# A change to a kernel

A Trainium2 kernel in raw Bass. Each change is traced through the code before it is run; then its result is given, and at the end why.

## The inputs

From the reference program:

~~~python
D_MODEL = 1024
BATCH = 1
SEQ = 1024
DEPTH = 2
DEC_BATCH = 8
DEC_SEQ = 8
PAST_LEN = 8192
PAGE_SIZE = 128
N_BRANCH = 4
D_BRANCH = D_MODEL // N_BRANCH
N_GROUPS = 4
GROUP_DIM = D_BRANCH // N_GROUPS
CONV_A_W = 3
CONV_B_W = 31
POOL_WINDOWS = (2, 4, 8, 16)
POOL_MAX = 16
CHUNK = 128
D_PLE = 256
D_FF = 2816
N_EXPERTS = 8
TOP_K = 2
D_FF_EXPERT = 3584
N_DENSE = (DEPTH + 1) // 2
N_MOE = DEPTH // 2
EPS = 1e-6
OFF_A_H = 0
OFF_A_B = OFF_A_H + D_BRANCH
OFF_A_C = OFF_A_B + D_BRANCH
OFF_CF_A = OFF_A_C + D_BRANCH
OFF_CF_B = OFF_CF_A + D_BRANCH
OFF_POOL = OFF_CF_B + D_BRANCH
OFF_U = OFF_POOL + D_BRANCH
OFF_V = OFF_U + D_BRANCH
OFF_GATE = OFF_V + D_BRANCH
IN_COLS = OFF_GATE + N_BRANCH * D_MODEL
kernel_name = 'gated_conv_pool_sgu_hybrid_step'
~~~

The reference program's inputs, by name, type and shape:

~~~text
x_prompt: float32 [1, 1024, 1024]
x_sample: float32 [8, 8, 1024]
state_conv_a: float32 [2, 8, 2, 256]
state_conv_b: float32 [2, 8, 30, 256]
state_pool: float32 [2, 8, 15, 256]
p_prompt: float32 [2, 1, 1024, 256]
p_sample: float32 [2, 8, 8, 256]
norm_mix_g: float32 [2, 1024]
w_in: float32 [2, 1024, 6144]
conv_a_w: float32 [2, 3, 256]
conv_b_w: float32 [2, 31, 256]
conv_b_bias: float32 [2, 256]
conv_b_ln_g: float32 [2, 256]
conv_b_ln_b: float32 [2, 256]
pool_w: float32 [2, 4, 64, 64]
pool_scale: float32 [2, 256]
sgu_ln_g: float32 [2, 256]
sgu_ln_b: float32 [2, 256]
sgu_w: float32 [2, 4, 128, 128]
sgu_b: float32 [2, 4, 128]
w_branch: float32 [2, 4, 256, 1024]
w_out: float32 [2, 1024, 1024]
norm_ffn_g: float32 [2, 1024]
ffn_w_gate: float32 [1, 1024, 2816]
ffn_w_up: float32 [1, 1024, 2816]
ffn_w_down: float32 [1, 2816, 1024]
router_w: float32 [1, 1024, 8]
moe_w_gate: float32 [1, 8, 1024, 3584]
moe_w_up: float32 [1, 8, 1024, 3584]
moe_w_down: float32 [1, 8, 3584, 1024]
norm_ple_g: float32 [2, 1024]
ple_w_gate: float32 [2, 1024, 1024]
ple_w_proj: float32 [2, 256, 1024]
final_norm_g: float32 [1024]
~~~

## The kernel

This version passes the check below. Parts that the changes do not touch are left out, as marked.

~~~python
from contextlib import ExitStack
import concourse.bass as bass
from concourse import mybir
F32 = mybir.dt.float32
F32R = mybir.dt.float32r
I32 = mybir.dt.int32
U32 = mybir.dt.uint32
ALU = mybir.AluOpType
ACT = mybir.ActivationFunctionType
AXX = mybir.AxisListType.X
P = 128
D = 1024
KC = D // P
DEPTH = 2
SEQ = 1024
NSEQ, DSEQ = 8, 8
NTOK = SEQ + NSEQ * DSEQ
NT = -(-NTOK // P)
DB = 256
DFF = 2816
# ... lines 21 to 27 stand in the diff
OFF_H, OFF_AB, OFF_AC, OFF_CFA, OFF_CFB, OFF_POOL, OFF_U, OFF_V, OFF_GATE = (DB * i for i in range(9))
# ... lines 29 to 32 left out
SLOTS = NE + PAIRS // CAP
FFN_GROUPS = DFF // 256
MOE_GROUPS = DFE // 256
# ... lines 36 to 43 left out
class Count:
    def __init__(self, sem=None):
        self.sem, self.n, self.terms = sem, 0, []
    def next(self):
        self.n += 1
        return self.sem
    def take(self, k=1):
        self.n += k
        return self.at(self.n)
    def at(self, n, mul=1, div=1):
        v = n // div * mul
        for reg, per in self.terms:
            assert per % div == 0
            v = v + reg * (per // div * mul)
        return v
    def before(self, back, mul=1):
        if self.n - back <= 0:
            assert not self.terms, "a wait in a loop against a value that may be zero"
            return None
        return self.at(self.n - back, mul)
# ... lines 64 to 68 left out
        self.eng, self.own, self.last = eng, Count(own), None
    def do(self, ins, sig=None):
        sig = sig or self.own
        ins.then_inc(sig.next(), 1)
        self.last = (sig, sig.n)
        return self.last
    def sync(self, mark=None):
        sig, n = mark or self.last
        self.eng.wait_ge(sig.sem, sig.at(n))
# ... lines 78 to 81 left out
def leave(counts, starts, per, times):
    for c, n0 in zip(counts, starts):
        assert c.n - n0 == per[c], (c.sem, c.n - n0, per[c])
        c.terms.pop()
        c.n = n0 + times * per[c]
def leave_items(counts, starts, per, reg):
    for c, n0 in zip(counts, starts):
        assert c.n - n0 == per[c], (c.sem, c.n - n0, per[c])
# ... lines 90 to 92 left out
def build(nc, A, O):
# ... lines 94 to 97 left out
    def at(name, shape, dt, off):
        return nc.alloc_sbuf_tensor_at(name, list(shape), dt, offset=off)
    def sb(name, shape, dt=F32):
        size = 4
        for s in shape[1:]:
            size *= s
        off = place[0]
# ... lines 105 to 121 stand in the diff
    RTOK = sb("RTOK", [P, NT])
    EPSC = sb("EPSC", [P, 1])
    WIN = sb("WIN", [P, 2])
    WINV = sb("WINV", [P, 2])
# ... lines 126 to 135 stand in the diff
                        ("BD", [64, GROUPS, 64]), ("BIAS", [P, 2, P]), ("LNG", [P, DB]), ("LNB", [P, DB]),
# ... lines 137 to 145 left out
    PA, PB, PC = 2, 30, 15
    WA, WB, WC = (p + SEQ + NSEQ * (p + DSEQ) for p in (PA, PB, PC))
# ... lines 148 to 153 left out
    UB = at("UB", [P, 2, NTOK], F32, AR2)
    ZA = at("ZA", [P, 2, WA], F32, AR2)
    YA = at("YA", [P, 2, NTOK], F32, AR2 + up(2 * WA * 4))
# ... lines 157 to 177 left out
    GS = at("GS", [P, 2, NTOK], F32, PH + 69632)
    XNEW = at("XNEW", [P, KC, NTOK], F32, PH)
    PTOK = at("PTOK", [P, NT, DB], F32, PH + 52224)
    PT = at("PT", [P, 2, NTOK], F32, PH + 34816)
    P_SPLIT = [halves_at("PT", PH + 34816, PH + 43520), halves_at("PTM", PH + 37888, PH + 46592)]
# ... lines 183 to 214 left out
    CNT = mo("CNT", [P, NE])
    BASE = at("BASE", [P, NE], F32, PH + 80000)
# ... lines 217 to 220 left out
    XF = [at(f"XF{i}", [P, KC, P], F32, PH + 4096 * i) for i in range(7)]
# ... lines 222 to 232 left out
    RWS = mo("RWS", [P, KC, 2 * NE], F32R)
# ... lines 234 to 261 left out
    PS = es.enter_context(nc.psum_tensor("PS", [P, 8, 512], F32))
    S = {n: sem(n) for n in (
        "raw_ready0", "raw_ready1", "folded", "hi_ready", "lo_ready", "pw_ready0", "pw_ready1", "pw_hi", "pw_lo",
        "mm_done", "evicted", "misc_done", "misc_free", "act_req", "act_done", "split_req", "split_hi", "split_done",
        "dve_own", "act_own", "pool_own", "consts", "x_loaded0", "x_loaded1", "x_loaded2", "weighted", "logits_ready", "places_ready", "rtok_ready", "squares_added", "par_loaded", "prs_loaded", "sgu_zeroed", "st_loaded", "sgu_loaded", "pbd_loaded",
# ... lines 267 to 273 stand in the diff
    item_kinds = [("col", None)] * 2 + [("col", None), ("col", None), ("row", None)] * (MOE_GROUPS - 1) + [("row", None)]
# ... lines 275 to 284 left out
    def pieces(j, buf, pad):
        t0, n = BLOCKS[j]
        out = []
        if t0 < SEQ:
            m = min(n, SEQ - t0)
            out.append((0, m, buf[:, pad + t0:pad + t0 + m]))
        if t0 + n > SEQ:
            s = buf[:, pad + SEQ:].rearrange("p (s t) -> p s t", s=NSEQ)[:, :, pad:]
            out.append((SEQ - t0, n - (SEQ - t0), s))
        return out
# ... lines 295 to 308 left out
    W_FFN = 3 * KC + KC + 3 * KC
    W_LAST_DOWN = W_FFN + 6 * FFN_GROUPS
    W_MIX1 = W_FFN + 6 * FFN_GROUPS + 3 * KC + 3 * KC
# ... lines 312 to 317 left out
    def spacer(eng):
        eng.sem_inc(S["spacer"], 1)
# ... lines 320 to 324 left out
    block = es.enter_context(nc.Block())
    @block.sync
    def _(sp):
# ... lines 328 to 335 left out
        def lo_value(t):
            v = t.n * 2 - 2 * RAW + 2
            for reg, per in t.terms:
                v = v + reg * (2 * per)
            return v
# ... lines 341 to 347 stand in the diff
                sp.dma_start(XIN[0:n, j, :], src).then_inc(S[f"x_loaded{block}"], 16)
        load_x(0)
        load_x(1)
        for l in range(DEPTH):
            w_in = A["w_in"][l]
            def gate_project(br):
                for j in range(4):
                    load(cols(w_in, OFF_GATE + br * D + j * DB))
# ... lines 356 to 431 left out
    @block.gpsimd
    def _(g):
# ... lines 434 to 443 stand in the diff
        g.iota(FIXT[:], pattern=[[0, 2], [1, 16]], base=1, channel_multiplier=0,
               allow_small_or_imprecise_dtypes=True).then_inc(S["consts"], 1)
# ... lines 446 to 467 left out
        def fold():
            kind, norm = kinds[kp[0]]
            own = kp[0] not in scalar_folds
            kp[0] += 1
            if norm is not None and own:
                s = tile.n % RAW
                g.wait_ge(S["par_ready"], 1)
# ... lines 475 to 513 left out
        for dst, pattern, base in ((IOT[:], [[1, NE]], 0), (RANKS[:], [[1, CAP]], 0), (CAPS[:], [[CAP, EXTRA]], CAP),
                                   (LEVEL[:], [[SIZES[1] - SIZES[0], len(SIZES) - 1]], SIZES[0]), (DESC[:], [[-1, NE]], 2 * NE),
                                   (LROW[:, 0, 0:NE * EXTRA], [[1, NE], [0, EXTRA]], 0), (LROW[:, 0, NE * EXTRA:NJ], [[1, NE]], 0)):
# ... lines 517 to 565 left out
    def _(pe):
        unit, q, m, pw = Count(), Count(S["mm_done"]), Count(S["misc_done"]), Count()
        split = Count()
        def use(n=1):
            pe.wait_ge(S["lo_ready"], unit.at(unit.n + n))
        def open_bank():
            wait(pe, S["evicted"], q.before(BANKS - 1))
            return q.n % BANKS
# ... lines 574 to 578 left out
        def product(bank, n, slot, hi, lo, splits=None):
            for k in range(KC):
                if splits is not None:
                    pe.wait_ge(S["split_done"], splits(k))
                wh, wl = WHI[slot][:, k, :], WLO[slot][:, k, :]
                pe.matmul(PS[:, bank, 0:n], wh, hi(k), start=(k == 0), stop=False)
# ... lines 585 to 601 stand in the diff
            for j in range(NT):
                n = tokens(j)
                for x, part in enumerate(parts):
                    ins = pe.matmul(PS[0:n, b, j:j + 1], part[:, j * P:j * P + n], ONES[:, 0:1], start=(x == 0), stop=(x == len(parts) - 1))
            ins.then_inc(m.next(), 1)
        def stats():
            pe.wait_ge(S["sq_ready"], sq.take())
# ... lines 609 to 615 stand in the diff
        def gate_project(ready, count, Y, splits=None, between=()):
            def branch(t0, n):
                b = open_bank()
                wh, wl = PWH[pw.n % 2], PWL[pw.n % 2]
                for k in range(2):
                    pe.matmul(PS[:, b, 0:n], wh[:, k, :], Y[0][:, k, t0:t0 + n], start=(k == 0), stop=False)
                    pe.matmul(PS[:, b, 0:n], wh[:, k, :], Y[1][:, k, t0:t0 + n], start=False, stop=False)
                    ins = pe.matmul(PS[:, b, 0:n], wl[:, k, :], Y[0][:, k, t0:t0 + n], start=False, stop=(k == 1))
                ins.then_inc(q.next(), 1)
            for d in range(KC):
# ... lines 626 to 641 stand in the diff
                pw.n += 1
# ... lines 643 to 656 left out
        def states_out(buf, tmp, pad):
            rows = NSEQ * pad
            lots = -(-rows // 120)
            pe.wait_ge(S["tok_ready"], so.take())
            for h in range(lots):
                n = rows // lots
                b = misc_bank()
                for c in range(2):
                    ins = pe.transpose(PS[0:n, b, c * P:(c + 1) * P], tmp[:, c, h * n:(h + 1) * n], IDF[:])
                ins.then_inc(m.next(), 1)
            b = misc_bank()
            for c in range(2):
                ins = pe.transpose(PS[0:pad, b, c * P:(c + 1) * P], buf[:, c, SEQ:SEQ + pad], IDF[:])
            ins.then_inc(m.next(), 1)
        def down(hi, lo, blocks, after=lambda d: None):
            use(2)
            s0, s1 = unit.n % HL, (unit.n + 1) % HL
            for d in range(KC):
                for t0, n in blocks:
                    b = open_bank()
                    for f, s in enumerate((s0, s1)):
                        pe.matmul(PS[:, b, 0:n], WHI[s][:, d, :], hi[:, f, t0:t0 + n], start=(f == 0), stop=False)
                        pe.matmul(PS[:, b, 0:n], WHI[s][:, d, :], lo[:, f, t0:t0 + n], start=False, stop=False)
                        ins = pe.matmul(PS[:, b, 0:n], WLO[s][:, d, :], hi[:, f, t0:t0 + n], start=False, stop=(f == 1))
# ... lines 681 to 691 stand in the diff
                b = open_bank()
# ... lines 693 to 703 left out
        for l in range(DEPTH):
# ... lines 705 to 728 stand in the diff
                b = misc_bank()
                pair = slice(unit.n % HL, unit.n % HL + 2)
                dst = PS[0:n, b, 0:DB].rearrange("p (h c) -> p h c", h=2)
# ... lines 732 to 744 left out
            for q4 in range(GROUPS):
                ins = pe.transpose(PS[0:64, b, q4 * 64:(q4 + 1) * 64], BDRAW[:, q4, :], IDF[0:64, 0:64])
# ... lines 747 to 753 stand in the diff
                    b = misc_bank()
# ... lines 755 to 761 left out
            for c in range(2):
                for h in range(2):
                    g4 = 2 * c + h
# ... lines 765 to 776 stand in the diff
                for t0, n in BLOCKS:
                    b = misc_bank()
# ... lines 779 to 788 stand in the diff
                pe.wait_ge(S["pbd_loaded"], 64 * (l + 1))
# ... lines 790 to 792 left out
                        pe.matmul(PS[:, b, 0:n], PBD[:, c, :], YP[:, c, t0:t0 + n], start=True, stop=True).then_inc(m.next(), 1)
# ... lines 794 to 809 stand in the diff
                hs.n = W_FFN
# ... lines 811 to 813 left out
                with nc.Fori(0, FFN_LOOP, engines=[pe.engine], hint_back_edge=True) as i:
                    cs = [unit, q, hs]
                    per = {unit: 12, q: 2 * (12 + 24), hs: 12}
# ... lines 817 to 822 left out
            else:
                further = pe.mark_branch_hint_location()
                assert q.n == Q_MIX1 + 24
                def logits(j):
                    t0, n = BLOCKS[j]
                    b = misc_bank()
                    for k in range(KC):
                        if k in (0, KC - 1):
                            pe.wait_ge(S["split_done"], W_MOE - 3 + (j + 1 if k else 0))
                        hi = lambda **f: pe.matmul(PS[0:2 * NE, b, 0:n], RWS[:, k, :], XHI[:, k, t0:t0 + n], **f)
# ... lines 833 to 836 left out
                        else:
                            lo_()
                            hi(start=False, stop=True).then_inc(m.next(), 1)
                def rows(j):
                    n = tokens(j)
                    summed = j < len(XF)
# ... lines 843 to 888 left out
                hs = Count()
# ... lines 890 to 892 left out
                per = {unit: 2 * len(item_kinds), q: MOE_GROUPS * 12, m: 14, hs: KC + 2 * MOE_GROUPS}
# ... lines 894 to 963 left out
                with nc.body("item_begin", valid_engines=[pe.engine]):
# ... lines 965 to 985 left out
                    splits = hs.n
# ... lines 987 to 1031 left out
                def sum_squares(j):
                    n = tokens(j)
                    pe.wait_ge(S["summed"], j + 1)
                    for k in range(2):
                        ins = pe.matmul(PS[0:n, sums, j:j + 1], TC[j % 2][:, k, 0:n], ONES[:, 0:1], start=(k == 0), stop=(k == 1))
                    if j < NT - 1:
                        ins.then_inc(S["sums_taken"], 1)
                    return ins
                pe.wait_ge(S["weights_ready"], 1)
                for j in range(NT):
                    n = tokens(j)
                    pe.wait_ge(S[f"gathered{j % GATHERS}"], 32 * (j // GATHERS + 1))
                    for h in range(2):
                        b = open_bank()
                        dst = PS[:, b, 0:4 * P].rearrange("p (k t) -> p k t", k=4)[:, :, 0:n]
# ... lines 1047 to 1057 left out
            if l == 0:
                last_down = W_FFN + 6 * FFN_GROUPS
# ... lines 1060 to 1066 stand in the diff
            n = tokens(j)
# ... lines 1068 to 1074 left out
    def _(act):
        halves, q, m = Count(S["hi_ready"]), Count(), Count()
        fold, req, split = Count(), Count(S["act_done"]), Count(S["split_hi"])
        scaled = Count(S["act_scaled"])
        kp = [0, kinds]
        def convert(misc=False):
# ... lines 1081 to 1084 left out
            if norm is not None and here:
                if half == 0:
                    act.wait_ge(S["par_ready"], 1)
                    act.wait_ge(S[f"raw_ready{tile % RAW}"], halves.at(halves.n, 16, 4) + 16)
                    w = WRAW[tile % RAW][:].rearrange("p (k n) -> p k n", k=KC)
                    for k in range(KC):
                        act.activation(w[:, k, :], w[:, k, :], ACT.Copy, scale=gain(norm)[:, k:k + 1]).then_inc(scaled.next(), 1)
                    act.wait_ge(scaled.sem, scaled.at(scaled.n))
# ... lines 1093 to 1102 left out
            act.activation(WHI[halves.n % HL][:], raw_view(tile % RAW, half, kind), ACT.Copy).then_inc(halves.next(), 1)
# ... lines 1104 to 1106 left out
        def split_x(src, dst, n, added=None):
# ... lines 1108 to 1118 left out
                    act.sem_inc(S["spacer"], 1)
# ... lines 1120 to 1133 left out
        def sigmoid_steps(w, following, after=lambda d: None):
# ... lines 1135 to 1152 left out
        def states_out_act(sample, prompt, pad, lots):
            for h in range(lots + 1):
                act.wait_ge(S["stage_full"], so.take())
                n = NSEQ * pad // lots if h < lots else pad
                dst = sample.rearrange("s r c -> (s r) c")[h * n:(h + 1) * n, :] if h < lots else prompt
                act.dma_start(dst, OUTST[0:n, :]).then_inc(S["stage_out"], 16)
        so = Count()
        for j in range(7):
# ... lines 1161 to 1167 stand in the diff
                q.n += 1
        m.n += 2
# ... lines 1170 to 1176 stand in the diff
                w = tokens(j)
                act.activation(XIN[0:w, j, :], XIN[0:w, j, :], ACT.Square, accum_out=RTOK[0:w, j:j + 1]).then_inc(S["row_squares"], 1)
        convert()
        load_pw(A["w_branch"][0, BR_D], 0)
        for l in range(DEPTH):
# ... lines 1182 to 1190 left out
            act.dma_start(O["v_p"][l, 0], V[:, NT - 2, :]).then_inc(S["v_out"], 16)
            act.dma_start(O["v_s"][l].rearrange("s t c -> (s t) c"), V[0:64, NT - 1, :]).then_inc(S["v_out"], 16)
            m.n += 4
            for c in range(2):
                convert()
                q.n += 3
                act.wait_ge(S["act_req"], req.at(req.n + 1))
                gp, gs = GLU[:, c, PB:PB + SEQ], GLU[:, c, PB + SEQ:].rearrange("p (s t) -> p s t", s=NSEQ)[:, :, PB:]
                act.activation(gp, gp, ACT.Sigmoid)
                act.activation(gs, gs, ACT.Sigmoid).then_inc(req.next(), 1)
# ... lines 1201 to 1242 left out
            if l == 0:
# ... lines 1244 to 1270 left out
                per = {halves: 12, q: 72, fold: 4, req: 12, split: 12}
# ... lines 1272 to 1279 left out
            else:
# ... lines 1281 to 1302 left out
                per = {halves: 2 * len(item_kinds), q: 12 * MOE_GROUPS, m: 14, req: 2 * MOE_GROUPS, split: KC + 2 * MOE_GROUPS}
                def prepare(k):
                    act.wait_ge(S["misc_done"], m.at(m.n + 1))
                    act.sem_inc(S["spacer"], 1)
# ... lines 1307 to 1352 left out
                with act.Fori(0, NE) as e:
# ... lines 1354 to 1357 left out
                    def conv():
# ... lines 1359 to 1362 left out
                                act.sem_inc(S["spacer"], 1)
# ... lines 1364 to 1385 left out
                        act.sem_inc(S["spacer"], 1)
# ... lines 1387 to 1412 left out
                        act.sem_inc(S["spacer"], 1)
# ... lines 1414 to 1432 left out
        for j in range(NT):
# ... lines 1434 to 1437 left out
            act.sem_inc(S["spacer"], 1)
# ... lines 1439 to 1441 left out
            act.wait_ge(S["y_full"], j + 1)
            dst = O["y_p"][0, j * P:(j + 1) * P, :] if j < NT - 1 else O["y_s"].rearrange("s t d -> (s t) d")
            act.sem_inc(S["spacer"], 1)
            act.dma_start(dst, YOUT[j % OUTS][0:n, :]).then_inc(S[f"outputs{j % OUTS}"], 16)
# ... lines 1446 to 1448 left out
        act.wait_ge(S["v_out"], 32 * DEPTH)
    @block.vector
    def _(dve):
        v = Engine(dve, S["dve_own"])
        conv, q, m = Count(S["lo_ready"]), Count(S["evicted"]), Count(S["misc_free"])
        req, split = Count(S["act_req"]), Count(S["split_done"])
        sreq = Count(S["split_req"])
        kp = [0, kinds]
        def convert():
            kind, norm = kp[1][kp[0] // 2]
            kp[0] += 1
            dve.wait_ge(S["hi_ready"], conv.at(conv.n + 1))
            s = conv.n % HL
            v.do(dve.tensor_tensor(WLO[s][:], raw_view(conv.n // 2 % RAW, conv.n % 2, kind), WHI[s][:].bitcast(F32), ALU.subtract), conv)
        def main_ready():
            dve.wait_ge(S["mm_done"], q.at(q.n + 1))
            return PS[:, q.n % BANKS, :]
# ... lines 1466 to 1471 stand in the diff
                return
            d, j, src, n_req, low, add = pending.pop()
            t0, n = BLOCKS[j]
            dve.wait_ge(S["split_hi"], sreq.at(n_req))
# ... lines 1476 to 1486 left out
        def split_x(d, j, src, low=True, add=True):
            dve.sem_inc(sreq.next(), 1)
            finish_x()
            pending.append((d, j, src, sreq.n, low, add))
        def norm_tokens():
# ... lines 1492 to 1494 left out
            request()
# ... lines 1496 to 1502 stand in the diff
                v.do(dve.tensor_tensor(dst, IDF[:].unsqueeze(1).to_broadcast([P, whole, P]),
                                       RTOK[:, c0:c0 + whole].unsqueeze(2).to_broadcast([P, whole, P]), ALU.mult))
                if n % P:
                    v.do(dve.tensor_scalar(T[j][:, whole * P:n], IDF[:, 0:n % P], RTOK[:, c0 + whole:c0 + whole + 1], None, ALU.mult))
# ... lines 1507 to 1513 stand in the diff
        def norm_rows():
            dve.wait_ge(S["row_squares"], NT)
# ... lines 1516 to 1522 left out
        def request():
            v.sync()
            dve.sem_inc(req.next(), 1)
            dve.wait_ge(S["act_done"], req.at(req.n))
# ... lines 1527 to 1534 left out
        def split_branch(Y, parts):
            v.sync()
            dve.sem_inc(req.next(), 1)
            dve.sem_inc(req.next(), 1)
            for c in range(2):
                dve.wait_ge(S["act_done"], req.at(req.n - 1 + c))
# ... lines 1541 to 1546 left out
        def merge_low(d):
            dve.wait_ge(S["split_hi"], split.at(split.n + 1))
# ... lines 1549 to 1557 stand in the diff
            return t[:, 0:n], req.n
        def gate_project(br_first, br_pulls, merge=False):
            def add_branch(d, j, t, served):
                t0, n = BLOCKS[j]
                ps = main_ready()
                dve.wait_ge(S["act_done"], req.at(served))
                dst = MIXED[:, d, t0:t0 + n]
                if br_first:
                    v.do(dve.tensor_tensor(dst, ps[:, 0:n], t, ALU.mult), q)
                    v.sync()
                else:
                    mk = v.do(dve.tensor_tensor(t, ps[:, 0:n], t, ALU.mult), q)
                    v.sync(mk)
                    v.do(dve.tensor_tensor(dst, dst, t, ALU.add))
                    v.sync()
            split_pw()
            for d in range(KC):
                convert()
                if merge and 1 <= d <= MERGE_EARLY:
                    merge_low(d - 1)
                if d == 0:
                    three = [gates(d, j, br_pulls) for j in range(3)]
                for j in range(3):
                    if j == 2 and d < KC - 1:
                        split_pw()
                    add_branch(d, j, *(gates(d, j, br_pulls) if d else three[j]))
                if merge:
                    dve.sem_inc(sreq.next(), 1)
# ... lines 1586 to 1602 stand in the diff
                             q if x == len(ds) - 1 else None)
# ... lines 1604 to 1607 left out
        def states_out(buf, tmp, pad, lots):
            for c in range(2):
                x = pad_sample(buf, c, pad)[:, :, DSEQ:]
                v.do(dve.tensor_copy(tmp[:, c, 0:NSEQ * pad].rearrange("p (s t) -> p s t", s=NSEQ), x), tok if c == 1 else None)
            for h in range(lots + 1):
                n = NSEQ * pad // lots if h < lots else pad
                ps = misc_ready()
                if stage.n:
                    dve.wait_ge(S["stage_out"], 16 * stage.n)
                v.do(dve.tensor_copy(OUTST[0:n, :], ps[0:n, 0:DB]), stage)
                v.sync()
                dve.sem_inc(m.next(), 1)
# ... lines 1620 to 1626 stand in the diff
            split_branch(whole, parts)
            dve.sem_inc(S["p_ready"], 1)
# ... lines 1629 to 1635 left out
        v.sync()
# ... lines 1637 to 1643 stand in the diff
        v.do(dve.reciprocal(FIXT[:], FIXT[:]))
# ... lines 1645 to 1648 left out
        dve.sem_inc(S["rtok_clear"], 1)
        ps = misc_ready()
# ... lines 1651 to 1657 stand in the diff
                sreq.n += 1
                v.do(dve.tensor_tensor(XLO[:, c, t0:t0 + n], ps[:, 0:n], XHF[:, c, t0:t0 + n], ALU.subtract), q)
# ... lines 1660 to 1664 left out
        dve.sem_inc(S["split_done"], sreq.n)
        dve.sem_inc(S["split_req"], sreq.n)
        convert()
        convert()
        for l in range(DEPTH):
            if l:
                for j, (t0, n) in enumerate(BLOCKS):
                    for d in range(KC):
                        dve.wait_ge(S["split_hi"], sreq.at(sreq.n - 3 * KC + j * KC + d + 1))
# ... lines 1674 to 1683 left out
                spread_rstd()
# ... lines 1685 to 1693 stand in the diff
                ps = misc_ready()
# ... lines 1695 to 1716 left out
            dve.sem_inc(req.next(), 1)
            dve.wait_ge(S["act_done"], req.at(req.n))
# ... lines 1719 to 1776 left out
            dve.wait_ge(S["v_out"], 32 * (l + 1))
# ... lines 1778 to 1786 left out
            for k in range(PA + 1):
                for c in range(2):
                    for src, dst in ((ZA[:, c, k:k + SEQ], YA[:, c, 0:SEQ]),
# ... lines 1790 to 1793 left out
                        else:
                            v.do(dve.scalar_tensor_tensor(dst, src, w, dst, ALU.mult, ALU.add))
# ... lines 1796 to 1805 stand in the diff
            split_branch(YA, YA_SPLIT)
# ... lines 1807 to 1823 left out
# ... lines 1824 to 1830 stand in the diff
                    v.do(dve.tensor_tensor(y, y, ps[:, 0:n], ALU.mult), m if c else None)
            v.sync()
            dve.sem_inc(req.next(), 1)
            dve.wait_ge(S["act_done"], req.at(req.n))
# ... lines 1835 to 1887 left out
            for d in range(KC):
                if not (l == 1 and d >= KC - LOOK):
                    convert()
                if l == 1 and d == 3:
                    dve.wait_ge(S["consts"], 11)
                    dve.wait_ge(S["rw_loaded"], 16)
# ... lines 1894 to 1902 left out
                    dve.sem_inc(S["rw_split"], 1)
# ... lines 1904 to 1910 stand in the diff
# ... lines 1911 to 1914 left out
            if l == 0:
# ... lines 1916 to 1919 left out
                def step(kind, g, last=False):
# ... lines 1921 to 1939 stand in the diff
                                dve.sem_inc(sreq.next(), 1)
                                dve.wait_ge(S["split_hi"], sreq.at(sreq.n))
# ... lines 1942 to 1960 left out
# ... lines 1961 to 1967 stand in the diff
                        step(*s)
                leave(cs, st, per, FFN_LOOP)
# ... lines 1970 to 1974 left out
            else:
# ... lines 1976 to 1980 left out
                for j, (t0, n) in enumerate(BLOCKS):
                    if j:
                        row_sums(j)
                    if j == 2:
                        row_sums(3)
                        norm_tokens()
                        dve.sem_inc(S["scale_ready"], 1)
# ... lines 1988 to 2060 left out
                dve.sem_inc(S["mask_ready"], 1)
# ... lines 2062 to 2071 left out
                dve.sem_inc(S["ids_ready"], 1)
# ... lines 2073 to 2078 left out
                cnt, base = CNT[0:SLOTS, :], BASE[0:SLOTS, :]
# ... lines 2080 to 2112 left out
                dve.sem_inc(S["list_ready"], 1)
# ... lines 2114 to 2123 left out
                per = {conv: 2 * len(item_kinds), q: 12 * MOE_GROUPS, m: 14, req: 2 * MOE_GROUPS, split: KC + 2 * MOE_GROUPS,
# ... lines 2125 to 2231 left out
                dve.sem_inc(S["weights_ready"], 1)
# ... lines 2233 to 2248 left out
                    dve.sem_inc(S["summed"], 1)
# ... lines 2250 to 2300 left out
            dve.sem_inc(S["y_full"], 1)
# ... lines 2302 to 2325 left out
~~~

## The check

Each version is built for the chip and then run in the instruction-level simulator with its race detector on. The run must end, and the outputs must be finite and agree with the reference within bounds. A version can fail by a data race, a semaphore race, a deadlock, NaN or inf, wrong values, a read of memory that it has not written, or a refusal by the build. The simulator fills memory that was never written with NaN and refuses most reads of bytes that still belong to an earlier tile.

## Change 1, to the kernel above

~~~diff
--- before.py
+++ after.py
@@ -21,7 +21,10 @@
 NE = 8
 DFE = 3584
 EPS = 1e-6
-BLOCKS = ((0, 384), (384, 384), (768, 320))
+BLOCKS = ((0, 256), (256, 416), (672, 416))
+TILED = ((0, 384), (384, 384), (768, 320))
+HALF = BLOCKS[0][1]
+WIDE = BLOCKS[1][1]
 GROUPS = 4
 WINDOWS = (2, 4, 8, 16)
 POOL_MAX = max(WINDOWS)
@@ -105,17 +108,18 @@
         place[0] += -(-size // 32) * 32
         names[name] = off
         return at(name, shape, dt, off)
-    XHI = sb("XHI", [P, KC, NTOK], F32R)
-    XLO = sb("XLO", [P, KC, NTOK], F32R)
+    X2 = sb("X2", [P, 2, KC, NTOK], F32R)
+    XHI, XLO = X2[:, 0], X2[:, 1]
     WRAW = [sb(f"WRAW{i}", [P, 2048]) for i in range(RAW)]
     WHI_RING = sb("WHI", [P, HL, KC, P], F32R)
     WLO_RING = sb("WLO", [P, HL, KC, P], F32R)
     WHI = [WHI_RING[:, i] for i in range(HL)]
     WLO = [WLO_RING[:, i] for i in range(HL)]
     RSTD = sb("RSTD", [P, NTOK])
-    T = [sb(f"T{i}", [P, 384]) for i in range(4)]
-    IDF = sb("IDF", [P, P])
+    T = [sb(f"T{i}", [P, WIDE]) for i in range(4)]
     IDR = sb("IDR", [P, P], F32R)
+    IDF = IDR[:].bitcast(F32)
+    EYE = T[3][:, 0:P]
     TRIL = sb("TRIL", [P, P])
     ONES = sb("ONES", [P, P])
     PAR = sb("PAR", [P, 4 * 38 + 7 * KC])
@@ -126,10 +130,10 @@
     FIXT = sb("FIXT", [P, 2, 16])
     PH = place[0]
     END = nc.sbuf_usable_end
-    XHF, XLF = XHI[:].bitcast(F32), XLO[:].bitcast(F32)
+    XHF, XLF = XHI.bitcast(F32), XLO.bitcast(F32)
     MIXED = at("MIXED", [P, KC, NTOK], F32, PH)
-    MLO = at("MLO", [P, KC, NTOK], F32R, PH)
-    MHI = at("MHI", [P, KC, NTOK], F32R, PH + 34816)
+    M2 = at("M2", [P, 2, KC, NTOK], F32R, PH)
+    MLO, MHI = M2[:, 0], M2[:, 1]
     o = PH
     sub = {}
     for name, shape in (("V", [P, NT, DB]), ("SWRAW", [P, GROUPS, P]), ("BDRAW", [64, GROUPS, 64]), ("WT", [P, GROUPS, P]),
@@ -267,7 +271,7 @@
         "diag_ready", "sq_ready", "sgu_weights", "v_ready", "br_a", "br_b", "br_c", "br_d", "yb_ready", "lnsq_ready", "pooled",
         "stage_full", "stage_out", *(f"outputs{i}" for i in range(OUTS)), "tok_ready", "p_loaded0", "p_loaded1", "p_ready", "mixed_ready", "rows_ready", "act_scaled", "xf_ready", "idx_ready", "first_known", "rw_split",
         "counts_ready", "items_ready", "scattered", "xg_ready", "xg_used", "xs_ready", "ys_full", "ys_out", *(f"gathered{i}" for i in range(GATHERS)), "gather_used", "combined",
-        "xnew_ready", "y_full", "v_out", "par_ready", "rw_loaded", "nrs_loaded", "rtok_clear", "row_squares", "scale_ready", "ids_ready", "mask_ready", "list_ready", "rows_written", "squared", "summed", "sums_taken", "weights_ready", "spacer")}
+        "identity", "xnew_ready", "y_full", "v_out", "par_ready", "rw_loaded", "nrs_loaded", "rtok_clear", "row_squares", "scale_ready", "ids_ready", "mask_ready", "list_ready", "rows_written", "squared", "summed", "sums_taken", "weights_ready", "spacer")}
     mix_l = lambda l: [("col", l)] * 4 + [("col", l)] * 4 + [("col", l)] * 3 + [("col", l)] * 4 + [("col", l)] * 1 + [("col", l)] * 8
     ffn_l = [("col", 2)] * 2 + [("col", 2), ("col", 2), ("row", None)] * (FFN_GROUPS - 1) + [("row", None)]
     kinds = mix_l(0) + [("col", None)] * 4 + ffn_l + [("col", 4)] * 4 + mix_l(1) + [("col", None)] * 4 + [("col", 5)] * 4
@@ -341,7 +345,7 @@
         def cols(w, c0, n=DB):
             return w.rearrange("(k p) n -> p k n", p=P)[:, :, bass.ds(c0, n)]
         def load_x(block):
-            t0, m = BLOCKS[block]
+            t0, m = TILED[block]
             for j in range(t0 // P, -(-(t0 + m) // P)):
                 n = tokens(j)
                 src = A["x_prompt"][0, j * P:(j + 1) * P, :] if j < NT - 1 else A["x_sample"].rearrange("s t d -> (s t) d")
@@ -434,10 +438,10 @@
         pool = Engine(g, S["pool_own"])
         tile = Count()
         kp = [0]
-        g.memset(IDF[:], 0.0).then_inc(S["pool_own"], 1)
+        g.memset(EYE, 0.0).then_inc(S["pool_own"], 1)
         g.memset(TRIL[:], 1.0).then_inc(S["pool_own"], 1)
         g.wait_ge(S["pool_own"], 2)
-        g.affine_select(out=IDF[:], in_=IDF[:], compare_op=ALU.not_equal, fill=1.0, base=0, pattern=[[-1, P]],
+        g.affine_select(out=EYE, in_=EYE, compare_op=ALU.not_equal, fill=1.0, base=0, pattern=[[-1, P]],
                         channel_multiplier=1).then_inc(S["consts"], 1)
         g.affine_select(out=TRIL[:], in_=TRIL[:], compare_op=ALU.is_ge, fill=0.0, base=0, pattern=[[1, P]],
                         channel_multiplier=-1).then_inc(S["consts"], 1)
@@ -585,17 +589,31 @@
                 pe.matmul(PS[:, bank, 0:n], wh, lo(k), start=False, stop=False)
                 ins = pe.matmul(PS[:, bank, 0:n], wl, hi(k), start=False, stop=(k == KC - 1))
             return ins
-        def blocks_of(HI, LO, splits=None, between=()):
+        def pair_product(bank, slot, X, hi, splits=None):
+            both = PS[:, bank, 0:2 * HALF].rearrange("p (h t) -> p h t", h=2)
+            for k in range(KC):
+                if splits is not None:
+                    pe.wait_ge(S["split_done"], splits(k))
+                pe.matmul(both, WHI[slot][:, k, :], X[:, :, k, 0:HALF], start=(k == 0), stop=False)
+                ins = pe.matmul(PS[:, bank, hi * HALF:(hi + 1) * HALF], WLO[slot][:, k, :], X[:, hi, k, 0:HALF], start=False, stop=(k == KC - 1))
+            return ins
+        def block_of(j, slot, X, hi, splits=None):
+            b = open_bank()
+            if j == 0:
+                ins = pair_product(b, slot, X, hi, splits)
+            else:
+                t0, n = BLOCKS[j]
+                ins = product(b, n, slot, lambda k: X[:, hi, k, t0:t0 + n], lambda k: X[:, 1 - hi, k, t0:t0 + n], splits)
+            ins.then_inc(q.next(), 1)
+        def blocks_of(X, hi, splits=None, between=()):
             slot = unit.n % HL
-            for j, (t0, n) in enumerate(BLOCKS):
-                b = open_bank()
-                product(b, n, slot, lambda k: HI[:, k, t0:t0 + n], lambda k: LO[:, k, t0:t0 + n],
-                        (lambda k: splits(j, k)) if splits else None).then_inc(q.next(), 1)
+            for j in range(len(BLOCKS)):
+                block_of(j, slot, X, hi, (lambda k: splits(j, k)) if splits else None)
                 if j < len(between):
                     between[j]()
-        def column_unit(HI, LO, splits=None, between=()):
+        def column_unit(X, hi=0, splits=None, between=()):
             use()
-            blocks_of(HI, LO, splits, between)
+            blocks_of(X, hi, splits, between)
             unit.n += 1
         def token_sums(*parts):
             b = misc_bank()
@@ -609,7 +627,7 @@
             token_sums(SQS)
         def spread():
             pe.wait_ge(S["diag_ready"], diag.take())
-            for j, (t0, n) in enumerate(BLOCKS):
+            for j, (t0, n) in enumerate(TILED):
                 b = misc_bank()
                 pe.matmul(PS[:, b, 0:n], ONES[:], T[j][:, 0:n], start=True, stop=True).then_inc(m.next(), 1)
         sq, diag = Count(), Count()
@@ -626,16 +644,15 @@
                 use()
                 slot = unit.n % HL
                 if d == 0:
-                    blocks_of(XHI, XLO, splits, between)
+                    blocks_of(X2, 0, splits, between)
                     pe.wait_ge(S[ready], count)
                     pe.wait_ge(S["pw_lo"], pw.n + 1)
                     for t0, n in BLOCKS:
                         branch(t0, n)
                 else:
-                    for t0, n in BLOCKS:
-                        b = open_bank()
-                        product(b, n, slot, lambda k: XHI[:, k, t0:t0 + n], lambda k: XLO[:, k, t0:t0 + n]).then_inc(q.next(), 1)
-                        if t0 == 0:
+                    for j, (t0, n) in enumerate(BLOCKS):
+                        block_of(j, slot, X2, 0)
+                        if j == 0:
                             pe.wait_ge(S["pw_lo"], pw.n + 1)
                         branch(t0, n)
                 unit.n += 1
@@ -681,11 +698,11 @@
                     ins.then_inc(q.next(), 1)
                 after(d)
             unit.n += 2
-        pe.wait_ge(S["consts"], 3)
+        pe.wait_ge(S["identity"], 1)
         pe.wait_ge(S["nrs_loaded"], 16 * 7)
         b = misc_bank()
         pe.transpose(PS[:, b, 0:7 * KC], NRS[:], IDF[0:7 * KC, 0:7 * KC]).then_inc(m.next(), 1)
-        for block, (t0, n) in enumerate(BLOCKS):
+        for block, (t0, n) in enumerate(TILED):
             tiles = range(t0 // P, -(-(t0 + n) // P))
             pe.wait_ge(S[f"x_loaded{block}"], 16 * len(tiles))
             for c in range(KC):
@@ -705,24 +722,23 @@
             def p_columns(tiles):
                 pe.wait_ge(S[f"p_loaded{l}"], 16 * NT)
                 for c in range(2):
-                    for t0, n in BLOCKS:
+                    for t0, n in TILED:
                         b = misc_bank()
                         for j in range(t0 // P, -(-(t0 + n) // P)):
                             w = tokens(j)
                             ins = pe.transpose(PS[:, b, j * P - t0:j * P - t0 + w], tiles[j][0:w, c * P:(c + 1) * P], IDF[0:w, 0:w])
                         ins.then_inc(m.next(), 1)
             if l:
-                column_unit(XHI, XLO, splits=lambda j, k: W_MIX1 + KC * j + k + 1, between=(stats, spread))
-                column_unit(XHI, XLO)
+                column_unit(X2, splits=lambda j, k: W_MIX1 + KC * j + k + 1, between=(stats, spread))
+                column_unit(X2)
             else:
                 use()
                 slot = unit.n % HL
-                for j, (t0, n) in enumerate(BLOCKS):
+                for j in range(len(BLOCKS)):
                     pe.wait_ge(S["evicted"], KC * (j + 1))
-                    b = open_bank()
-                    product(b, n, slot, lambda k: XHI[:, k, t0:t0 + n], lambda k: XLO[:, k, t0:t0 + n]).then_inc(q.next(), 1)
+                    block_of(j, slot, X2, 0)
                 unit.n += 1
-                column_unit(XHI, XLO, between=(spread,))
+                column_unit(X2, between=(spread,))
             use(2)
             for j in range(NT):
                 n = tokens(j)
@@ -747,7 +763,7 @@
             ins.then_inc(m.next(), 1)
             states_in()
             for _ in range(3):
-                column_unit(XHI, XLO)
+                column_unit(X2)
             pe.wait_ge(S["v_ready"], l + 1)
             for c in range(2):
                 for jj in range(2):
@@ -765,12 +781,12 @@
                     ins = pe.matmul(PS[64 * h:64 * h + 64, b, c * 64:c * 64 + 64], V[0:64, NT - 1, g4 * 64:g4 * 64 + 64], BD[:, g4, :],
                                     start=True, stop=True)
             ins.then_inc(m.next(), 1)
-            column_unit(XHI, XLO)
+            column_unit(X2)
             gate_project("br_d", l + 1, U_SPLIT, between=(lambda: states_out(GLU, YB, PB),))
             for _ in range(4):
-                column_unit(XHI, XLO)
-            column_unit(XHI, XLO, between=(lambda: states_out(ZA, YA, PA),))
-            column_unit(XHI, XLO)
+                column_unit(X2)
+            column_unit(X2, between=(lambda: states_out(ZA, YA, PA),))
+            column_unit(X2)
             gate_project("br_a", l + 1, YA_SPLIT)
             def channel_sums():
                 pe.wait_ge(S["yb_ready"], l + 1)
@@ -779,10 +795,10 @@
                     for k in range(2):
                         ins = pe.matmul(PS[:, b, 0:n], ONES[:], YB[:, k, t0:t0 + n], start=(k == 0), stop=(k == 1))
                     ins.then_inc(m.next(), 1)
-            column_unit(XHI, XLO, between=(channel_sums,))
+            column_unit(X2, between=(channel_sums,))
             pe.wait_ge(S["lnsq_ready"], l + 1)
             token_sums(SQB[:, 0, :], SQB[:, 1, :])
-            column_unit(XHI, XLO, between=(spread,))
+            column_unit(X2, between=(spread,))
             gate_project("br_b", l + 1, YB_SPLIT, between=(lambda: states_out(ZP, YP, PC),))
             def pool_weights():
                 pe.wait_ge(S["pooled"], l + 1)
@@ -794,16 +810,16 @@
             gate_project("br_c", l + 1, YP_SPLIT, between=(pool_weights,))
             for d in range(KC):
                 merged = (W_FFN if l == 0 else W_MOE) - 3 * KC - KC
-                column_unit(MHI, MLO, splits=(lambda j, k: merged + k + 1) if d == 0 else None)
+                column_unit(M2, 1, splits=(lambda j, k: merged + k + 1) if d == 0 else None)
             if l == 0:
                 hs = Count()
                 def step(kind, g, first=False):
                     if kind == "GU":
                         for u in range(4):
                             if first and u == 0:
-                                column_unit(XHI, XLO, splits=lambda j, k: W_FFN - 3 * KC + 3 * k + j + 1, between=(stats, spread))
+                                column_unit(X2, splits=lambda j, k: W_FFN - 3 * KC + 3 * k + j + 1, between=(stats, spread))
                             else:
-                                column_unit(XHI, XLO)
+                                column_unit(X2)
                     else:
                         pe.wait_ge(S["split_done"], hs.take(2 * 3))
                         down(HHI[g % 2], HLO[g % 2], BLOCKS)
@@ -1060,7 +1076,7 @@
                 gate_project("p_ready", 1, P_SPLIT[0], splits=lambda j, k: last_down + 3 * k + j + 1,
                              between=(lambda: (p_columns([PTOK[:, i, :] for i in range(NT)]), stats()), spread))
             else:
-                gate_project("p_ready", 2, P_SPLIT[1], splits=lambda j, k: hs.at(hs.n + min(6 * j + 6, 2 * NT)), between=(spread,))
+                gate_project("p_ready", 2, P_SPLIT[1], splits=lambda j, k: hs.at(hs.n + 2 * -(-sum(BLOCKS[j]) // P)), between=(spread,))
         stats()
         pe.wait_ge(S["xnew_ready"], 3 * KC)
         for j in range(NT):
@@ -1161,7 +1177,7 @@
             src = (A["norm_mix_g"][j % 2] if j < 2 else A["norm_ffn_g"][j % 2] if j < 4 else A["norm_ple_g"][j % 2] if j < 6
                    else A["final_norm_g"])
             act.dma_start(NRS[j * KC:(j + 1) * KC, :], src.rearrange("(k p) -> k p", p=P)).then_inc(S["nrs_loaded"], 16)
-        for t0, n in BLOCKS:
+        for t0, n in TILED:
             for c in range(KC):
                 act.wait_ge(S["mm_done"], q.n + 1)
                 act.activation(XHI[:, c, t0:t0 + n], PS[:, q.n % BANKS, 0:n], ACT.Copy).then_inc(split.next(), 1)
@@ -1170,7 +1186,7 @@
         convert()
         convert()
         act.wait_ge(S["rtok_clear"], 1)
-        for block, (t0, n) in enumerate(BLOCKS):
+        for block, (t0, n) in enumerate(TILED):
             tiles = range(t0 // P, -(-(t0 + n) // P))
             act.wait_ge(S[f"x_loaded{block}"], 16 * len(tiles))
             for j in tiles:
@@ -1466,6 +1482,15 @@
         def misc_ready():
             dve.wait_ge(S["misc_done"], m.at(m.n + 1))
             return PS[:, 6 + m.n % 2, :]
+        def scaled(j, out):
+            t0, n = BLOCKS[j]
+            ps = main_ready()
+            if j == 0:
+                v.do(dve.tensor_reduce(out, ps.rearrange("p (h t) -> p t h", h=2), AXX, ALU.add), q)
+                v.sync()
+                v.do(dve.tensor_tensor(out, out, RSTD[:, t0:t0 + n], ALU.mult))
+            else:
+                v.do(dve.tensor_tensor(out, ps[:, 0:n], RSTD[:, t0:t0 + n], ALU.mult), q)
         pending = []
         def finish_x():
             if not pending:
@@ -1496,7 +1521,7 @@
             v.do(dve.reciprocal(RTOK[:], RTOK[:]))
             v.sync()
         def diagonals():
-            for j, (t0, n) in enumerate(BLOCKS):
+            for j, (t0, n) in enumerate(TILED):
                 whole = n // P
                 dst = T[j][:, 0:whole * P].rearrange("p (j t) -> p j t", t=P)
                 c0 = t0 // P
@@ -1507,7 +1532,7 @@
             v.sync()
             dve.sem_inc(S["diag_ready"], 1)
         def spread_rstd():
-            for t0, n in BLOCKS:
+            for t0, n in TILED:
                 ps = misc_ready()
                 v.do(dve.tensor_copy(RSTD[:, t0:t0 + n], ps[:, 0:n]), m)
             v.sync()
@@ -1549,9 +1574,8 @@
             v.do(dve.tensor_tensor(MLO[:, d, :], MIXED[:, d, :], MHI[:, d, :].bitcast(F32), ALU.subtract), split)
         def gates(d, j, pulls=0):
             t0, n = BLOCKS[j]
-            ps = main_ready()
             t = T[j] if d == 0 else T[req.n % 2]
-            v.do(dve.tensor_tensor(t[:, 0:n], ps[:, 0:n], RSTD[:, t0:t0 + n], ALU.mult), q)
+            scaled(j, t[:, 0:n])
             v.sync()
             dve.sem_inc(req.next(), 1)
             background(pulls)
@@ -1586,17 +1610,19 @@
         def padded_unit(buf, pad, c, times=False, tmp=[0]):
             convert()
             for j, (t0, n) in enumerate(BLOCKS):
-                ps = main_ready()
-                ps_r = ps
                 if times:
                     t = T[2 + tmp[0] % 2]
                     tmp[0] += 1
-                    v.do(dve.tensor_tensor(t[:, 0:n], ps[:, 0:n], RSTD[:, t0:t0 + n], ALU.mult), q)
+                    scaled(j, t[:, 0:n])
                     v.sync()
                     for a, b, dst in pieces(j, buf[:, c, :], pad):
                         v.do(dve.tensor_tensor(dst, dst, shaped(t[:, a:a + b], dst), ALU.mult))
                     v.sync()
+                elif j == 0:
+                    ((a, b, dst),) = pieces(j, buf[:, c, :], pad)
+                    scaled(j, dst)
                 else:
+                    ps = main_ready()
                     ds = pieces(j, buf[:, c, :], pad)
                     for x, (a, b, dst) in enumerate(ds):
                         v.do(dve.tensor_tensor(dst, shaped(ps[:, a:a + b], dst), shaped(RSTD[:, t0 + a:t0 + a + b], dst), ALU.mult),
@@ -1620,7 +1646,7 @@
         tok, stage = Count(S["tok_ready"]), Count(S["stage_full"])
         def p_columns(whole, parts):
             for c in range(2):
-                for t0, n in BLOCKS:
+                for t0, n in TILED:
                     ps = misc_ready()
                     v.do(dve.tensor_copy(whole[:, c, t0:t0 + n], ps[:, 0:n]), m)
             v.sync()
@@ -1637,7 +1663,7 @@
         dve.sem_inc(S["sgu_zeroed"], 1)
         v.do(dve.reciprocal(WINV[:], WIN[:]))
         dve.wait_ge(S["consts"], 3)
-        v.do(dve.tensor_copy(IDR[:], IDF[:]))
+        v.do(dve.tensor_copy(IDR[:], EYE), Count(S["identity"]))
         for c in range(2):
             v.do(dve.tensor_scalar(FIXT[:, c, :], FIXT[:, c, :], WIN[:, c:c + 1], None, ALU.min))
         v.sync()
@@ -1651,7 +1677,7 @@
         v.do(dve.tensor_copy(PAR[:, 152:152 + 7 * KC], ps[:, 0:7 * KC]), m)
         v.sync()
         dve.sem_inc(S["par_ready"], 1)
-        for j, (t0, n) in enumerate(BLOCKS):
+        for j, (t0, n) in enumerate(TILED):
             for c in range(KC):
                 ps = main_ready()
                 dve.wait_ge(S["split_hi"], sreq.n + 1)
@@ -1685,9 +1711,8 @@
             v.do(dve.memset(MV[:], 1.0))
             for c in range(2):
                 convert()
-                for t0, n in BLOCKS:
-                    ps = main_ready()
-                    v.do(dve.tensor_tensor(UB[:, c, t0:t0 + n], ps[:, 0:n], RSTD[:, t0:t0 + n], ALU.mult), q)
+                for j, (t0, n) in enumerate(BLOCKS):
+                    scaled(j, UB[:, c, t0:t0 + n])
             convert()
             for j in range(NT):
                 n = tokens(j)
@@ -1796,10 +1821,9 @@
                 v.sync()
             for c in range(2):
                 convert()
-                for t0, n in BLOCKS:
-                    ps = main_ready()
+                for j, (t0, n) in enumerate(BLOCKS):
                     t = T[2]
-                    v.do(dve.tensor_tensor(t[:, 0:n], ps[:, 0:n], RSTD[:, t0:t0 + n], ALU.mult), q)
+                    scaled(j, t[:, 0:n])
                     v.sync()
                     v.do(dve.tensor_tensor(YA[:, c, t0:t0 + n], YA[:, c, t0:t0 + n], t[:, 0:n], ALU.mult))
                     v.sync()
@@ -1824,7 +1848,7 @@
             padded_unit(ZP, PC, 0)
             norm_tokens()
             diagonals()
-            for t0, n in BLOCKS:
+            for t0, n in TILED:
                 ps = misc_ready()
                 for c in range(2):
                     y = YB[:, c, t0:t0 + n]
@@ -1904,7 +1928,12 @@
                 for j, (t0, n) in enumerate(BLOCKS):
                     ps = main_ready()
                     t = T[sreq.n % 2][:, 0:n]
-                    v.do(dve.tensor_tensor(t, ps[:, 0:n], XHF[:, d, t0:t0 + n], ALU.add), q)
+                    if j == 0:
+                        v.do(dve.tensor_tensor(t, ps[:, 0:n], XHF[:, d, t0:t0 + n], ALU.add))
+                        v.sync()
+                        v.do(dve.tensor_tensor(t, ps[:, n:2 * n], t, ALU.add), q)
+                    else:
+                        v.do(dve.tensor_tensor(t, ps[:, 0:n], XHF[:, d, t0:t0 + n], ALU.add), q)
                     v.sync()
                     v.do(dve.tensor_tensor(t, t, XLF[:, d, t0:t0 + n], ALU.add))
                     v.sync()
@@ -1921,19 +1950,17 @@
                     if kind == "GU":
                         for f in range(2):
                             convert()
-                            for t0, n in BLOCKS:
-                                ps = main_ready()
-                                v.do(dve.tensor_tensor(GS[:, f, t0:t0 + n], ps[:, 0:n], RSTD[:, t0:t0 + n], ALU.mult), q)
+                            for j, (t0, n) in enumerate(BLOCKS):
+                                scaled(j, GS[:, f, t0:t0 + n])
                                 v.sync()
                                 dve.sem_inc(req.next(), 1)
                         for f in range(2):
                             convert()
                             for j, (t0, n) in enumerate(BLOCKS):
-                                ps = main_ready()
                                 t = T[sreq.n % 2][:, 0:n]
                                 if f == 0 and j == 0:
                                     dve.wait_ge(S["act_done"], req.at(req.n))
-                                v.do(dve.tensor_tensor(t, ps[:, 0:n], RSTD[:, t0:t0 + n], ALU.mult), q)
+                                scaled(j, t)
                                 v.sync()
                                 v.do(dve.tensor_tensor(t, t, GS[:, f, t0:t0 + n], ALU.mult))
                                 v.sync()
@@ -1961,7 +1988,7 @@
                 for s in head:
                     step(*s)
                 cs = [conv, q, req, split, sreq, v.own]
-                per = {conv: 12, q: 72, req: 12, split: 12, sreq: 12, v.own: 12}
+                per = {conv: 12, q: 72, req: 12, split: 12, sreq: 12, v.own: 20}
                 with dve.Fori(0, FFN_LOOP) as i:
                     st = looped(cs, i, per)
                     for s in body:
~~~

### Trace

1. The diff, in order:
- BLOCKS becomes 256/416/416, TILED keeps 384/384/320, HALF=256, WIDE=416.
- X2 and M2 hold the hi/lo pairs. T grows to WIDE. IDF becomes a view of IDR, and EYE is T[3][:, 0:128]. XHF/XLF are bitcasts of views.
- New semaphore "identity". load_x uses TILED. The GpSimd identity goes into EYE.
- PE gets pair_product, block_of and new blocks_of/column_unit signatures. spread, the input transposes and p_columns use TILED. The start wait changes to "identity". PLE split counts change.
- ACT uses TILED for the input copies and squares.
- DVE gets scaled(). diagonals, spread_rstd, p_columns and the YB scaling use TILED. Residual eviction adds two halves. v.own per trip goes from 12 to 20.

2. Geometry. 256+416+416=1088=NTOK. `pieces` at block 2 gives SEQ-t0=352 prompt columns and 64 sample columns; block 0 has one piece, so `((a, b, dst),) = pieces(...)` unpacks. 416 fp32 fits a 512-column bank and T's 416 columns.

3. Layout. X2 takes 2*8*1088*4=69632 bytes, as two 34816-byte tensors did. M2[:,0] is at PH and M2[:,1] at PH+34816, the old MLO and MHI addresses. T grows 4*128=512 bytes and IDF gives back 512, so PH is unmoved. The views keep shape [P, KC, NTOK].

4. pair_product. For k=0, `pe.matmul(both, ..., start=(k == 0), stop=False)` writes columns 0:512 of the bank, so both halves start fresh. Then WLO times X[hi] accumulates in half hi. After k=7, half hi holds Whi*Xhi+Wlo*Xhi and the other holds Whi*Xlo. The moving operand is [P,2,256], 512 columns, with a later step of 8*1088=8704 elements, inside the partition row. For M2, hi=1 selects MHI and columns 256:512; the sum is the same three products. Does the low half need a stop flag? The Trainium skill's PSUM page says that on hardware the last-matmul flag has no observable effect, the bits stay set and data is readable after synchronisation. The increment rides on the last matmul, and the skill's TensorE page states matmuls complete in program order, so both halves are complete.

5. Every eviction of a j==0 main bank must add halves. Users: gates, padded_unit (both arms), UB, YA multiplication, both GU halves, and the MHI/MLO residual. The first ones call scaled; the residual adds ps[:, 0:n] then ps[:, n:2n] with n=256. branch() products and down() still use plain n-wide output and plain eviction: add_branch reads ps[:, 0:n]. The V unit multiplies tokens per tile and does not use blocks_of. Each reader matches its writer.

6. scaled at j=0: the tensor_reduce input is [P,256,2] from PSUM and its output is [P,256] fp32, one PSUM input. `v.do(..., q)`, `v.sync()`, then in-place multiply by RSTD on own. The release by q happens after the only PSUM read. The residual signals q only on its second read, after a sync. Could the final own-signalled write be missed by a later sync on a q mark? In UB, blocks 1 and 2 follow on the same strict FIFO engine. The old block 2 of padded_unit had the same form, own on the first piece and q on the last. Where the next reader follows directly (gates, t in GU, GS), v.sync() comes right after scaled and waits on own.

7. Loop totals. Per GU there are four units, each with one j=0 block, so four additional own signals; two GU per trip give 8. 12+8=20, as written. q per trip is unchanged: reduce takes the single q signal. 4*3*2 plus 24*2 is 72.

8. Act wait moved ahead in GU: `dve.wait_ge(S["act_done"], ...)` now precedes the mm_done wait inside scaled. Nothing was signalled between the two, so both orders need the same two conditions.

9. Identity. GpSimd memsets EYE, waits pool_own 2, selects, signals consts. DVE waits consts 3, copies EYE to IDR and signals identity. PE waits identity 1 before NRS transposes. Does dropping consts 3 lose TRIL or FIXT order? identity comes after the DVE wait for 3, so it implies it. DVE reads IDF in diagonals without waiting on identity itself, but earlier `misc_ready()` for PAR waits on a transpose that PE issued after identity. 0 and 1 are exact in float32r. T[3] is next written by DVE, the engine that read it.

10. Initial x. XHI/XLO are written by TILED, 8 evictions per block. Layer 0 waits evicted KC*(j+1): j=0 reads 0:256 with 0:384 ready; j=1 reads 256:672 with 0:768 ready; j=2 has all. PE, ACT and DVE all enumerate TILED here, and load_x gives x_loaded 3, 3, 3 tiles, matching.

11. Spread. diagonals write T[0..2] with whole=3,3,2 plus 64 columns; PE spreads by TILED; spread_rstd copies by TILED, and the YB multiplication consumes the spread banks by TILED. BLOCKS here would give 416//128=3 and misaligned columns; all printed sides use TILED. p_columns is TILED on PE and DVE. channel_sums and pool_weights stay BLOCKS on PE; the pool weight and channel evictions on DVE are left out.

12. Last PLE. The wait is 2*ceil((t0+n)/128): 4, 12, 18. Block 1 ends at 672, in tile 5, needing six tiles, 12 signals; the last is 2*NT=18. The old values 6, 12, 18 followed the same two-per-tile rule. Layer 1's first unit waits KC*j+k+1 and the FFN waits 3*k+j+1; DVE's printed loops produce in BLOCKS order.

13. MoE routing: logits(j) reads BLOCKS[j] with wait W_MOE-3+j+1, produced by the residual loop in BLOCKS order. The interleaving of rows(j), which reads 128-token tiles, against logits is left out. Tile 2 now belongs to block 1, but no printed line shows a read too early.

14. Weighing. No fault follows from the printed lines. The riskiest new access is the two-half bank, closed by the j==0 arms of scaled and the residual, and by the start over all 512 columns. The remaining doubt is hidden block-to-tile assumptions in the MoE part. The forecast is a pass.

Verdict before the run: it passes the check (chance of passing: 77 in 100).

### Result

The version passed the check. It also gave the right result on a Trainium2 chip.

## Why change 1 passed

A near version read memory that it had not written, or went out of bounds:

~~~text
RuntimeError: Attempt to read data for sbuf tensor IDR_60 (id: 17) accessed memory that's potentially conflicting with
  - IDF_59 (line 102, 
~~~

From that version to this one:

~~~diff
--- before.py
+++ after.py
@@ -118,6 +118,7 @@
     RSTD = sb("RSTD", [P, NTOK])
     T = [sb(f"T{i}", [P, WIDE]) for i in range(4)]
-    IDF = sb("IDF", [P, P])
-    IDR = at("IDR", [P, P], F32R, names["IDF"])
+    IDR = sb("IDR", [P, P], F32R)
+    IDF = IDR[:].bitcast(F32)
+    EYE = T[3][:, 0:P]
     TRIL = sb("TRIL", [P, P])
     ONES = sb("ONES", [P, P])
@@ -271,5 +272,5 @@
         "stage_full", "stage_out", *(f"outputs{i}" for i in range(OUTS)), "tok_ready", "p_loaded0", "p_loaded1", "p_ready", "mixed_ready", "rows_ready", "act_scaled", "xf_ready", "idx_ready", "first_known", "rw_split",
         "counts_ready", "items_ready", "scattered", "xg_ready", "xg_used", "xs_ready", "ys_full", "ys_out", *(f"gathered{i}" for i in range(GATHERS)), "gather_used", "combined",
-        "xnew_ready", "y_full", "v_out", "par_ready", "rw_loaded", "nrs_loaded", "rtok_clear", "row_squares", "scale_ready", "ids_ready", "mask_ready", "list_ready", "rows_written", "squared", "summed", "sums_taken", "weights_ready", "spacer")}
+        "identity", "xnew_ready", "y_full", "v_out", "par_ready", "rw_loaded", "nrs_loaded", "rtok_clear", "row_squares", "scale_ready", "ids_ready", "mask_ready", "list_ready", "rows_written", "squared", "summed", "sums_taken", "weights_ready", "spacer")}
     mix_l = lambda l: [("col", l)] * 4 + [("col", l)] * 4 + [("col", l)] * 3 + [("col", l)] * 4 + [("col", l)] * 1 + [("col", l)] * 8
     ffn_l = [("col", 2)] * 2 + [("col", 2), ("col", 2), ("row", None)] * (FFN_GROUPS - 1) + [("row", None)]
@@ -438,8 +439,8 @@
         tile = Count()
         kp = [0]
-        g.memset(IDF[:], 0.0).then_inc(S["pool_own"], 1)
+        g.memset(EYE, 0.0).then_inc(S["pool_own"], 1)
         g.memset(TRIL[:], 1.0).then_inc(S["pool_own"], 1)
         g.wait_ge(S["pool_own"], 2)
-        g.affine_select(out=IDF[:], in_=IDF[:], compare_op=ALU.not_equal, fill=1.0, base=0, pattern=[[-1, P]],
+        g.affine_select(out=EYE, in_=EYE, compare_op=ALU.not_equal, fill=1.0, base=0, pattern=[[-1, P]],
                         channel_multiplier=1).then_inc(S["consts"], 1)
         g.affine_select(out=TRIL[:], in_=TRIL[:], compare_op=ALU.is_ge, fill=0.0, base=0, pattern=[[1, P]],
@@ -698,5 +699,5 @@
                 after(d)
             unit.n += 2
-        pe.wait_ge(S["consts"], 3)
+        pe.wait_ge(S["identity"], 1)
         pe.wait_ge(S["nrs_loaded"], 16 * 7)
         b = misc_bank()
@@ -1663,4 +1664,5 @@
         v.do(dve.reciprocal(WINV[:], WIN[:]))
         dve.wait_ge(S["consts"], 3)
+        v.do(dve.tensor_copy(IDR[:], EYE), Count(S["identity"]))
         for c in range(2):
             v.do(dve.tensor_scalar(FIXT[:, c, :], FIXT[:, c, :], WIN[:, c:c + 1], None, ALU.min))
~~~

The version holds because every reader of the re-laid buffers uses bytes written under the same tensor. The easiest place to break was the identity matrix. GpSimd builds it in `EYE`, a slice of `T[3]`. The line `v.do(dve.tensor_copy(IDR[:], EYE), Count(S["identity"]))` then writes it into `IDR`, and `IDF = IDR[:].bitcast(F32)` is a view of that tensor, not a second one. PE waits for `identity` before its first printed transpose.

The near version kept `IDF = sb("IDF", [P, P])` and placed a separate tensor over it with `at("IDR", [P, P], F32R, names["IDF"])`. It had no copy, so GpSimd wrote under `IDF`, and a read under `IDR` met bytes owned by `IDF`. The message says so: reading `IDR_60` touched memory conflicting with `IDF_59`. The rule comes from the check and the message. The reading instruction is not named; it is likely a use of the float32r identity in lines left out.

The other large risk was the two-half bank. `start=(k == 0)` covers all 512 columns, and each printed j == 0 eviction of a `pair_product` bank adds both halves: `scaled` by a reduce, the residual by two adds. The loop total matches: eight extra own signals per trip give 20. The near version's values on a chip: not run.

The trace in hindsight. No step states a falsehood. Step 9 decided the identity's order: copy after `consts` 3, `identity` 1 before the transposes. It did not ask under which tensor name the bytes are written and read, the point on which the near version failed. Step 14 named the two-half bank as riskiest; steps 4, 5 and 7 closed it on printed lines. Recounted: 256+416+416=1088, 8*1088=8704, 24+48=72, 12+8=20, and waits 4, 12, 18. Steps 11 and 13 rested partly on left-out lines: the channel and pool evictions, and the MoE row interleaving. The run settles both, and the chip gave the right result too.

To carry over. When a change merges two on-chip constants to save space, check that the bytes are written and read under one tensor, with a bitcast view for the other dtype, since this simulator refuses most reads through a second tensor of bytes that were last written through the first.
